# A change to a kernel

A Trainium2 kernel in Tile. Each change is traced through the code before it is run; then its result is given, and at the end why.

## The inputs

From the reference program:

~~~python
D_MODEL = 1024
BATCH = 1
SEQ = 1024
DEPTH = 1
DEC_BATCH = 1
DEC_SEQ = 1024
PAST_LEN = 128
HEAD_DIM = 64
N_HEADS_A = D_MODEL // (2 * HEAD_DIM)
N_HEADS_B = D_MODEL // (2 * HEAD_DIM)
N_KV_B = N_HEADS_B // 4
WIDTH_A = N_HEADS_A * HEAD_DIM
WIDTH_B = N_HEADS_B * HEAD_DIM
MIX_WIDTH = WIDTH_A + WIDTH_B
KV_WIDTH_B = N_KV_B * HEAD_DIM
IN_COLS = 3 * WIDTH_A + WIDTH_B + 2 * KV_WIDTH_B
IN_SPLITS = (WIDTH_A, 2 * WIDTH_A, 3 * WIDTH_A, 3 * WIDTH_A + WIDTH_B, 3 * WIDTH_A + WIDTH_B + KV_WIDTH_B)
DILATED_PATTERNS = ((128, 1), (512, 4), (2048, 16))
N_MEM = 256
N_HEADS_MEM = 4
HEAD_DIM_MEM = D_MODEL // N_HEADS_MEM
D_FF = 2816
CONV_W = 3
GRID_W = 64
ROPE_THETA = 10000.0
Q_BLOCK = 128
LN_EPS = 1e-5
RMS_EPS = 1e-6
kernel_name = 'hybrid_dilated_axial_gqa_encoder'
_first_inputs = setup_inputs
_narrow_inputs = setup_inputs
~~~

The reference program's inputs, by name, type and shape:

~~~text
x_prompt: float32 [1, 1024, 1024]
x_sample: float32 [1, 1024, 1024]
mem_prompt: float32 [1, 256, 1024]
mem_sample: float32 [1, 256, 1024]
w_in: float32 [1, 1024, 2304]
q_norm_g: float32 [1, 64]
k_norm_g: float32 [1, 64]
out_norm_a: float32 [1, 512]
out_norm_b: float32 [1, 512]
w_o: float32 [1, 1024, 1024]
ln1_g: float32 [1, 1024]
ln1_b: float32 [1, 1024]
wc_q: float32 [1, 1024, 1024]
wc_k: float32 [1, 1024, 1024]
wc_v: float32 [1, 1024, 1024]
wc_o: float32 [1, 1024, 1024]
ln2_g: float32 [1, 1024]
ln2_b: float32 [1, 1024]
w_up: float32 [1, 1024, 5632]
conv_w: float32 [1, 3, 2816]
conv_b: float32 [1, 2816]
w_down: float32 [1, 2816, 1024]
ln3_g: float32 [1, 1024]
ln3_b: float32 [1, 1024]
~~~

## The kernel

This version passes the check below. Parts that the changes do not touch are left out, as marked.

~~~python
import itertools
import math
from contextlib import ExitStack
import numpy as np
import concourse.bass as bass
import concourse.tile as tile
from concourse import mybir
F32 = mybir.dt.float32
F32R = mybir.dt.float32r
AF = mybir.ActivationFunctionType
ALU = mybir.AluOpType
X = mybir.AxisListType.X
D = 1024
T = 1024
NT = 8
NMEM = 256
DFF = 2816
NFF = DFF // 128
ALPHA = 2.0 ** 0.25
LN_EPS = 1e-5
RMS_EPS = 1e-6
BIG = 1.0e30
def _angles(pos, dim):
    inv = np.float32(10000.0) ** (-np.arange(0, dim, 2, dtype=np.float32) / np.float32(dim))
    ang = pos.astype(np.float32)[:, None] * inv.astype(np.float32)[None, :]
    return np.cos(ang).astype(np.float32), np.sin(ang).astype(np.float32)
# ... lines 27 to 57 left out
def bcast_rows(ap, n):
    return bass.AP(tensor=ap.tensor, offset=ap.offset, ap=[[0, 128], [1, n]])
class Trunk:
    def __init__(self, ctx, tc, a, taps=None):
        self.ctx, self.tc, self.nc, self.a = ctx, tc, tc.nc, a
        self.taps = taps or {}
        nc = self.nc
        P = lambda name, bufs=1, **k: ctx.enter_context(tc.tile_pool(name=name, bufs=bufs, **k))
        self.dram = P("dram", 1, space=bass.MemoryType.DRAM)
        self.const = P("const")
        self.resid = P("resid", 2, side="right")
        self.raw = P("raw", 3, side="right")
        self.small = P("small", 4, side="right")
        self.psum = P("psum", 2, space=bass.MemoryType.PSUM)
        self.flip = 0
    def pA(self):
        return self.psum.tile([128, 1024], F32, name="pS")
    def at_slot(self, i, shape):
        return self.slots[i].tile(shape, F32R, name="t8")
    def wtile(self, name="cs"):
        return self.wk.tile([128, 512], F32, name=name)
    def pT(self):
        return self.psum.tile([128, 512], F32, name="pT")
    def pO(self):
        return self.psum.tile([128, 512], F32, name="pO")
    def pB(self):
        self.flip ^= 1
        return self.pT() if self.flip else self.pO()
    def copy(self, out, in_, scale=None):
        if scale is None:
            self.nc.scalar.activation(out, in_, AF.Copy)
        else:
            self.nc.scalar.activation(out, in_, AF.Copy, scale=scale)
    def split(self, hi, lo, src):
        self.copy(hi, src)
        self.dve_mark = self.nc.vector.tensor_sub(lo, src, hi.bitcast(F32))
    def hsplit(self, hi, lo, src):
        self.wsplit(hi, lo, src, True)
    def wsplit(self, hi, lo, raw, act=False, dve=False):
        nc = self.nc
        if act:
            self.copy(hi, raw)
        else:
            nc.gpsimd.tensor_scalar(hi, raw, 1.0, 0.0, op0=ALU.mult, op1=ALU.add)
        return (nc.vector if dve else nc.gpsimd).tensor_sub(lo, raw, hi.bitcast(F32))
    def mm3(self, out, sh, sl, mh, ml, start, stop):
        mm = self.nc.tensor.matmul
        mm(out, sh, mh, start=start, stop=False)
        mm(out, sh, ml, start=False, stop=False)
        mm(out, sl, mh, start=False, stop=stop)
    def dma(self, out, in_, more=False):
        with ExitStack() as es:
            for i in ([self.sp_last] if self.sp_last else []) + ([self.hold.pop(0)] if self.hold and not more else []):
                es.enter_context(self.tc.issue_after(i.ins))
            self.sp_last = self.nc.sync.dma_start(out, in_)
    def rpow(self, out, ms):
        self.nc.gpsimd.tensor_tensor(out, ms, self.neghalf[:, :1].to_broadcast(list(ms.shape)), op=ALU.pow)
    def constants(self):
        nc, a, const = self.nc, self.a, self.const
        self.ident = const.tile([128, 128], F32, name="ident")
        nc.scalar.dma_start(self.ident, a["ident"])
        self.ln2c = const.tile([128, 2, 8], F32, name="ln2c")
        nc.scalar.dma_start(self.ln2c, a["ln2c"])
        self.neghalf = const.tile([128, 1], F32, name="neghalf")
        nc.vector.memset(self.neghalf, -0.5)
    def conv_constants(self):
        nc, a, const = self.nc, self.a, self.const
        cw = const.tile([128, 128], F32, name="cw")
        nc.vector.memset(cw, 0.0)
        for j in range(3):
            nc.sync.dma_start(cw[j * NFF:(j + 1) * NFF], a["conv_w"][0, j].rearrange("(f c) -> f c", c=128))
        nc.sync.dma_start(cw[3 * NFF:4 * NFF], a["conv_b"][0].rearrange("(f c) -> f c", c=128))
        p = self.pB()
        nc.tensor.transpose(p[:, :128], cw, self.ident)
        self.cwt = const.tile([128, 4, NFF], F32, name="cwt")
        nc.vector.tensor_copy(self.cwt.rearrange("p j f -> p (j f)"), p[:, :4 * NFF])
    def mem_in(self, xl):
        nc, a = self.nc, self.a
        mm = [self.resid.tile([128, 2, 2, 2, 512], F32R, name="mT", tag="res") for _ in range(2)]
        self.mT = mT = [mm[i // 2][:, i % 2] for i in range(4)]
        for i in range(4):
            m = xl.tile([128, 2, 512], F32, name="xt")
            nc.sync.dma_start(m, a["memT"][:, 2 * i:2 * i + 2])
            self.split(mT[i][:, :, 0], mT[i][:, :, 1], m)
    def cross_prep(self, G, U):
        nc, a, tc = self.nc, self.a, self.tc
        with ExitStack() as es:
            P = lambda name, bufs, side="left": es.enter_context(
                tc.tile_pool(name=name, bufs=bufs, side=side, reuse_waits="tile"))
# ... lines 147 to 152 left out
            def colblock(w, dt):
                r = self.raw.tile([128, 8, 128], F32, name="raw")
                nc.sync.dma_start(r, a[w][0].rearrange("(k p) c -> p k c", p=128)[:, :, dt * 128:(dt + 1) * 128])
                return r
            def proj(w, dt, scale):
                r = colblock(w, dt)
                t = next(wp).tile([128, 2, 8, 128], F32R, name="wcs")
# ... lines 160 to 164 left out
                o = kp.tile([128, 2, 512], F32R, name="kvT")
# ... lines 166 to 169 left out
            for h in range(4):
                kt, wq = [], []
                for d in range(2):
                    dt = 2 * h + d
                    kt.append(proj("wc_k", dt, -0.0625))
                    r = self.raw.tile([128, D], F32, name="raw")
                    self.marks.append(nc.sync.dma_start(r, a["wc_qT"][dt * 128:(dt + 1) * 128]))
                    t = next(wp).tile([128, 2, 1024], F32R, name="wcs")
                    self.split(t[:, 0], t[:, 1], r)
                    wq.append(t)
                for k in range(8):
# ... lines 181 to 184 left out
                    o = ev.tile([128, 512], F32, name="gev", tag="cev")
# ... lines 186 to 192 left out
            for h in range(4):
                vt, wo = [], []
                for d in range(2):
                    dt = 2 * h + d
                    vt.append(proj("wc_v", dt, 1.0))
                    r = self.raw.tile([128, D], F32, name="raw")
                    self.marks.append(nc.sync.dma_start(r, a["wc_o"][0, dt * 128:(dt + 1) * 128]))
                    t = next(wp).tile([128, 2, 1024], F32R, name="wcs")
                    self.wsplit(t[:, 0], t[:, 1], r)
                    wo.append(t)
                for g in range(2):
                    for mt in range(2):
                        c = slice(g * 256 + mt * 128, g * 256 + mt * 128 + 128)
                        for n in range(2):
# ... lines 207 to 211 left out
                            o = ev.tile([128, 512], F32, name="uev", tag="cev")
# ... lines 213 to 216 left out
                            self.last_out = nc.sync.dma_start(U[g][n, h * 2 + mt], o)
    def transpose_to(self, t8, k0, src, n):
        nc = self.nc
        p = self.pA()
        for k in range(n):
            nc.tensor.transpose(p[:, k * 128:(k + 1) * 128], src[:, k * 128:(k + 1) * 128], self.ident)
        v = p[:, :n * 128].rearrange("p (k c) -> p k c", k=n)
        self.split(t8[:, 0, k0:k0 + n], t8[:, 1, k0:k0 + n], v)
    def wload(self, src, n=512, fast=0, kps=range(4), after=None, tiles=None):
        out = []
        for kp in kps:
            r = self.raw.tile([128, 2, n], F32, name="raw")
            with self.tc.issue_after(after.ins) if after else ExitStack():
                self.w_dma = self.nc.sync.dma_start(r, src(kp))
            t = tiles[kp] if tiles else self.wts.tile([128, 2, 2, n], F32R, name="wts")
            self.wsplit(t[:, :, 0], t[:, :, 1], r, fast > 0, fast > 1 or (fast == 1 and kp % 2 == 0))
            out.append(t)
        return out
    def gemm(self, out, t8, w, ks=range(8)):
        for k in ks:
            wk = w[k // 2]
            self.mm3(out, t8[:, 0, k], t8[:, 1, k], wk[:, k % 2, 0], wk[:, k % 2, 1], k == 0, k == 7)
    def phase_in(self, g, S, tabd):
# ... lines 240 to 243 left out
        P = lambda name, bufs=1, side="right": es.enter_context(
            self.tc.tile_pool(name=name, bufs=bufs, side=side, reuse_waits="tile"))
        xl, tabp, wk, vs, t1p = P("xl", 2, "left"), [P("tab0"), P("tab1")], P("rope", 2), P("vs", 3), P("t1p", 4)
        xT = []
        def x_in(ct):
            xt = xl.tile([128, 8, 128], F32, name="xt")
            t8 = self.t8.tile([128, 2, 8, 128], F32R, name="t8")
# ... lines 251 to 261 left out
        tabs = [tabp[i].tile([128, 4, 8, 64], F32, name="tabs") for i in range(2)]
        def load_tabs():
            for i in range(2):
                if g:
                    nc.sync.dma_start(tabs[i], tabd[:, 4 * i:4 * i + 4])
                    continue
                with self.tc.issue_after(self.w_dma.ins):
                    for j in range(0, 4, 2):
                        nc.sync.dma_start(tabs[i][:, j:j + 2], a["tabs"][:, 4 * i + j:4 * i + j + 2])
        def gain_tabs():
            for q, gn in ((0, "q_norm_g"), (1, "k_norm_g")):
                gt = tabp[1].tile([128, 64], F32, name=f"gt{q}")
# ... lines 274 to 285 left out
        def rope(p, nh, ct, tab, half):
            nb = 64 // (2 * half)
            pv = p.rearrange("p (h b s e) -> p h b s e", h=nh, b=nb, s=2)
            t1 = t1p.tile([128, 512], F32, name="t1")[:, :nh * 64]
            t2 = wk.tile([128, 512], F32, name="t2")[:, :nh * 64]
# ... lines 291 to 301 left out
        def headnorm(p, t1, nh):
            sq = wk.tile([128, 512], F32, name="t2")[:, :nh * 64]
            nc.scalar.activation(sq, p, AF.Square)
            ss = self.small.tile([128, 8], F32, name="ss")[:, :nh]
            nc.vector.reduce_sum(ss, sq.rearrange("p (h e) -> p h e", h=nh), axis=X)
            nc.vector.tensor_scalar(ss, ss, 1.0 / 64, RMS_EPS, op0=ALU.mult, op1=ALU.add)
            self.rpow(ss, ss)
            tv = t1.rearrange("p (h e) -> p h e", h=nh)
            nc.gpsimd.tensor_mul(tv, tv, ss[:, :, None].to_broadcast([128, nh, 64]))
        def va_out(p, ct):
            v = t1p.tile([128, 512], F32, name="t1")
            self.copy(v, p)
            for m in range(2):
                d = S["va"][ct * 128 + 64 * m:ct * 128 + 64 * m + 64].rearrange("(r l) c -> l r c", r=4)
                nc.sync.dma_start(d, v[64 * m:64 * m + 64])
        def vb_out(p, ct):
            v = vs.tile([128, 2, 2, 64], F32R, name="vs1", bufs=3)
            self.split(v[:, :, 0], v[:, :, 1], p.rearrange("p (h e) -> p h e", h=2))
            nc.sync.dma_start(S["vb"][ct * 128:(ct + 1) * 128], v.bitcast(F32))
        def qk_out(t1, n, dst, ct, perm):
# ... lines 322 to 325 left out
            v = vs.tile([128, 2, n, 128], F32R, name=f"vs{n}", bufs=2 if n > 1 else 3)
# ... lines 327 to 335 left out
        todo = []
        for ch in range(5):
# ... lines 338 to 359 left out
            elif ch == 4 and g:
                w4 = self.resid.tile([128, 4, 2, 2, 256], F32R, name="res")
# ... lines 362 to 395 left out
    def attention(self, g, S):
        nc, a = self.nc, self.a
        es = ExitStack()
        P = lambda name, bufs=1: es.enter_context(
            self.tc.tile_pool(name=name, bufs=bufs, reuse_waits="tile"))
# ... lines 401 to 411 left out
        turn = {}
        def slot(pools):
            i = turn[id(pools)] = turn.get(id(pools), -1) + 1
            return pools[i % len(pools)]
# ... lines 416 to 419 left out
        phase = mk.tile([128, 2, 256], F32, name="phase")
        band = mk2.tile([128, 3, 256], F32, name="band")
        gain = {}
        def gain_loads():
            for nme in ("out_norm_a", "out_norm_b"):
                gain[nme] = gn.tile([128, 512], F32, name=nme)
                self.dma(gain[nme], bcast_rows(a[nme], 512))
        o1s = self.resid.tile([128, 8, 512], F32, name="res")
        o2s = self.resid.tile([128, 8, 512], F32, name="res")
        st1 = stp.tile([128, 8, 2, 8], F32, name="st1")
        st2 = stp.tile([128, 8, 2, 8], F32, name="st2")
        def q_load(src, h, i):
            q = qp[i].tile([128, 1024], F32R, name="qst")
            for l in range(2):
                self.dma(q[64 * l:64 * l + 64].bitcast(F32), src[64 * (h % 2):64 * (h % 2) + 64, l, h // 2], l == 1)
            return q
        def k_load(src, h, i):
            k = kp[i].tile([128, 2, 1024], F32R, name="kst")
            for u in range(2):
                self.dma(k[64 * u:64 * u + 64].bitcast(F32), src[64 * (h % 2):64 * (h % 2) + 64, :, h // 2])
            return k
        def psplit(hi, lo, p, pool):
            if pool:
                r = op.tile([128, 512], F32, name="praw")
                self.copy(r, p)
                r = r.rearrange("p (a c) -> p a c", a=4)
                self.pool_mark = self.wsplit(hi, lo, r)
            else:
                self.split(hi, lo, p.rearrange("p (a c) -> p a c", a=4))
        hd = {}
        def a_loads(h):
# ... lines 451 to 453 left out
            e["qc"] = qcp.tile([128, 4, 256], F32R, name="qc")
# ... lines 455 to 463 left out
            e["v1"] = slot(v1p).tile([128, 8, 128], F32, name="v1")
            self.dma(e["v1"], S["vc"][:, hs].rearrange("(n p) c -> p n c", p=128))
            v2 = e["v2"] = slot(v2p).tile([128, 11, 128], F32, name="v2")
# ... lines 467 to 470 left out
        def a_unit(h, kind, u):
            e = {}
            def qk():
# ... lines 474 to 488 left out
                s = e["s"] = sp.tile([128, 4, 256], F32, name="s")
# ... lines 490 to 500 left out
            def tp():
                s = e["s"]
                pt = e["pt"] = ptp.tile([128, 4, 2, 128], F32, name="pta", tag="pt")
# ... lines 504 to 528 left out
            def pv2():
                pass
            return qk, tp, pv1, pv2
        cmb = {}
        def combine_head():
            o1v = S["o1"].rearrange("(l r) c -> l r c", r=4)
            s1v = S["s1"].rearrange("(l r) c -> l r c", r=4)
            for b in range(2):
                nc.sync.dma_start(s1v[b * 128:(b + 1) * 128], st1[:, b:8:2].rearrange("p t s h -> p t (s h)"))
                nc.sync.dma_start(o1v[b * 128:(b + 1) * 128], o1s[:, b:8:2])
            st1n = stp.tile([128, 8, 2, 8], F32, name="st1n")
            nc.sync.dma_start(st1n.rearrange("p t s h -> p t (s h)"), S["s1"].rearrange("(t p) c -> p t c", p=128))
            cmb["st1n"] = st1n
        def combine_weights():
            st1n = cmb["st1n"]
            mn, w1, w2, dd, t = (stp.tile([128, 8, 8], F32, name=n) for n in ("mn", "w1", "w2", "dd", "t"))
# ... lines 545 to 556 left out
        def rmsnorm(o, gn):
            self.rmsnorm(o, gn, nm.tile([128, 512], F32, name="rsq"), sm.tile([128, 1], F32, name="rss"))
        def combine(ct):
            o1 = nm.tile([128, 512], F32, name="o1n")
            nc.sync.dma_start(o1, S["o1"][ct * 128:(ct + 1) * 128])
            v1_ = o1.rearrange("p (h e) -> p h e", h=8)
            v2_ = o2s[:, ct].rearrange("p (h e) -> p h e", h=8)
            with self.tc.issue_after(self.pool_mark.ins), self.tc.issue_after(self.dve_mark.ins):
                combine_rows(ct, o1, v1_, v2_)
        def combine_rows(ct, o1, v1_, v2_):
            nc.gpsimd.tensor_mul(v1_, v1_, cmb["w1"][:, ct, :, None].to_broadcast([128, 8, 64]))
            nc.vector.tensor_mul(v2_, v2_, cmb["w2"][:, ct, :, None].to_broadcast([128, 8, 64]))
            nc.gpsimd.tensor_add(o2s[:, ct], o2s[:, ct], o1)
            rmsnorm(o2s[:, ct], gain["out_norm_a"])
        bd = {}
        def b_loads(kv):
            if kv == 0:
                bd["v"] = slot(v2p).tile([128, 8, 2, 128], F32R, name="v2")
                self.dma(bd["v"].bitcast(F32), S["vb"].rearrange("(t p) h u e -> p t h (u e)", p=128))
                bd["ob"] = self.resid.tile([128, 8, 512], F32, name="res")
            bd["ks", kv] = k_load(S["kb"], kv, 2 * kv)
        def b_q(h):
            bd["qs", h] = q_load(S["qb"], h, (h + 2) % 8)
        def b_unit(cp, h, cc):
            ct = 2 * cp + cc
            key = (cp, h)
            def qk():
                q, ks = bd["qs", h], bd["ks", h // 4]
                if cc == 0:
                    bd["den", key] = sm.tile([128, 2], F32, name="den")
# ... lines 587 to 592 left out
                mn = sm.tile([128, 1], F32, name="mn")
                nc.vector.tensor_reduce(mn, p, axis=X, op=ALU.min)
                s = bd["s", ct, h] = sp.tile([128, 1024], F32, name="s")
                nc.scalar.activation(s, p, AF.Exp, bias=mn, scale=-1.0, accum_out=bd["den", key][:, cc:cc + 1])
            def tp():
                s = bd.pop(("s", ct, h))
                if cc == 0:
                    bd["pt", key] = [ptp.tile([128, 8, 2, 128], F32R, name="ptb", tag="pt") for _ in range(2)]
                hi, lo = bd["pt", key]
                for half in range(2):
                    p = self.pT()
                    for c in range(4):
                        k = half * 4 + c
                        nc.tensor.transpose(p[:, c * 128:(c + 1) * 128], s[:, k * 128:(k + 1) * 128], self.ident)
                    kk = slice(half * 4, half * 4 + 4)
                    psplit(hi[:, kk, cc], lo[:, kk, cc], p, half == 1 and (cp, h) < (3, 5))
            def pv1():
                if cc == 0:
                    return
                hl = bd.pop(("pt", key))
                po = self.pO()
                for k in range(8):
                    for l in range(2):
                        nc.tensor.matmul(po[:, :256], bd["v"][:, k, h // 4], hl[l][:, k].rearrange("p a b -> p (a b)"),
                                         start=k == 0 and l == 0, stop=k == 7 and l == 1)
                ot = bd["ot", key] = op.tile([128, 2, 256], F32, name="ot")
                self.copy(ot[:64, 1], po[64:, :256])
                nc.vector.tensor_add(ot[:64, 0], po[:64, :256], ot[:64, 1])
            def pv2():
# ... lines 622 to 624 left out
                rd = sm.tile([128, 2], F32, name="rd")
# ... lines 626 to 638 left out
        def at(i, f, *args):
            hooks.setdefault(i, []).append((f, args))
# ... lines 641 to 651 left out
        for ct in range(NT):
# ... lines 653 to 670 left out
    def rmsnorm(self, o, gn, sq, ss):
        nc = self.nc
        nc.scalar.activation(sq, o, AF.Square, accum_out=ss)
        nc.vector.tensor_scalar(ss, ss, 1.0 / 512, RMS_EPS, op0=ALU.mult, op1=ALU.add)
        self.rpow(ss, ss)
        nc.vector.scalar_tensor_tensor(o, o, ss, gn, op0=ALU.mult, op1=ALU.mult)
    def ln_load(self, i):
        nc, a = self.nc, self.a
        g = self.lnp.tile([128, D], F32, name="lng")
        b = self.lnp.tile([128, D], F32, name="lnb")
        nc.sync.dma_start(g, bcast_rows(a[f"ln{i}_g"], D))
        nc.sync.dma_start(b, bcast_rows(a[f"ln{i}_b"], D))
        return g, b
    def layernorm(self, y, gb, cut=0):
        nc = self.nc
        mv = self.small.tile([128, 2], F32, name="bmv")
        rs = self.small.tile([128, 2], F32, name="brs")
        st = self.small.tile([128, 2, 6], F32, name="bst")
        for j in range(2):
            nc.vector.bn_stats(st[:, j], y[:, j * 512:(j + 1) * 512])
        nc.vector.bn_aggr(mv, st)
        nc.vector.tensor_scalar_add(rs[:, 0:1], mv[:, 1:2], LN_EPS)
        self.rpow(rs[:, 0:1], rs[:, 0:1])
        l, r = slice(0, cut), slice(cut, D)
        if cut:
            nc.vector.scalar_tensor_tensor(y[:, l], y[:, l], mv[:, 0:1], gb[0][:, l],
                                           op0=ALU.subtract, op1=ALU.mult)
        nc.vector.tensor_scalar(rs[:, 1:2], mv[:, 0:1], rs[:, 0:1], -1.0, op0=ALU.mult, op1=ALU.mult)
        nc.scalar.activation(y[:, r], y[:, r], AF.Identity, bias=rs[:, 1:2], scale=rs[:, 0:1])
        last = nc.gpsimd.tensor_mul(y[:, r], y[:, r], gb[0][:, r])
        if cut:
            last = nc.gpsimd.tensor_add(y[:, r], y[:, r], gb[1][:, r])
            nc.vector.scalar_tensor_tensor(y[:, l], y[:, l], rs[:, 0:1], gb[1][:, l], op0=ALU.mult, op1=ALU.add)
        else:
            nc.vector.tensor_add(y, y, gb[1])
        return last
    def standardize(self, out, y, st):
        nc = self.nc
        mv = self.small.tile([128, 2], F32, name="bmv")
        rs = self.small.tile([128, 2], F32, name="brs")
        nc.vector.bn_aggr(mv, st)
        nc.vector.tensor_scalar_add(rs[:, 0:1], mv[:, 1:2], LN_EPS)
        self.rpow(rs[:, 0:1], rs[:, 0:1])
        nc.vector.tensor_scalar(rs[:, 1:2], mv[:, 0:1], rs[:, 0:1], -1.0, op0=ALU.mult, op1=ALU.mult)
        nc.scalar.activation(out, y, AF.Identity, bias=rs[:, 1:2], scale=rs[:, 0:1])
    def phase_mid(self, g, S, o2s, ob, G, U, yD):
        nc, a = self.nc, self.a
        es = ExitStack()
        P = lambda name, bufs=1: es.enter_context(
            self.tc.tile_pool(name=name, bufs=bufs, side="right", reuse_waits="tile"))
        esl = ExitStack()
        self.lnp = esl.enter_context(self.tc.tile_pool(name="lnp", bufs=1, side="right", reuse_waits="tile"))
# ... lines 723 to 725 left out
        gain = self.raw.tile([128, 512], F32, name="raw")
        self.dma(gain, bcast_rows(a["out_norm_b"], 512))
        gb = self.ln_load(1)
        mT = []
        def m_t(ct):
            if ct >= NT - 2:
                self.rmsnorm(ob[:, ct], gain, wtile(),
                             self.small.tile([128, 1], F32, name="rss"))
            t8 = self.at_slot(len(mT), [128, 2, 8, 128])
            self.transpose_to(t8, 0, o2s[:, ct], 4)
            self.transpose_to(t8, 4, ob[:, ct], 4)
            mT.append(t8)
        for ct in range(2):
            m_t(ct)
        y = [self.resid.tile([128, 4, D], F32, name="res") for _ in range(2)]
        yt = lambda ct: y[ct // 4][:, ct % 4]
        x1T = []
        after = []
# ... lines 744 to 765 left out
        def btile(i):
            bt[i] = [self.at_slot(j, [128, 4, 512]) for j in home[i]]
        def block(i, j, src, pool=False):
            c = slice(j * 128, j * 128 + 128)
            (self.hsplit if pool else self.split)(bt[i][0][:, :, c], bt[i][1][:, :, c], src.rearrange("p (k t) -> p k t", k=4))
# ... lines 771 to 773 left out
        def sums(j):
            add, sub = [(nc.vector if j > 1 else nc.gpsimd).__getattribute__(o) for o in ("tensor_add", "tensor_sub")]
            b11, b21, b12, b22 = rawq(0, 0, j), rawq(1, 0, j), rawq(0, 1, j), rawq(1, 1, j)
            t3, t2, t1 = [wtile(n) for n in ("cs", "xr", "cs")]
            t4 = wtile("xr") if j else self.mx.tile([128, 512], F32, name="t4")
# ... lines 779 to 789 left out
        def late(i, bs):
            btile(i)
            for b in bs:
                block(i, b, kept.pop() if i == 4 else rawq(*quarter[i], b), i == 3)
        def x2t(ct, xs, p=None):
            p = self.pA() if p is None else p
            for k in range(8):
                nc.tensor.transpose(p[:, k * 128:(k + 1) * 128], xs[:, k * 128:(k + 1) * 128], self.ident)
            for k in range(8):
                o, i = yt(ct)[:, k * 128:(k + 1) * 128], p[:, k * 128:(k + 1) * 128]
                if k > 3:
                    nc.vector.tensor_scalar(o, i, self.ln2c[:, 0, k:k + 1], self.ln2c[:, 1, k:k + 1],
                                            op0=ALU.mult, op1=ALU.add)
                else:
                    nc.scalar.activation(o, i, AF.Identity, bias=self.ln2c[:, 1, k:k + 1],
                                         scale=self.ln2c[:, 0, k:k + 1])
            j = ct // 2
            if ct % 2 == 0:
                if j == 3:
                    block(1, 3, rawq(0, 0, 3))
                    block(2, 3, rawq(1, 0, 3))
                return
            if j == 0:
                for i in (6, 7, 5):
                    btile(i)
            if j == 1:
                late(4, (0,))
            sums(j)
            if j == 2:
                late(1, (0, 1, 2))
            if j == 3:
                block(3, 3, rawq(1, 1, 3))
        todo = [(self.transpose_to, (x1T[c], 0, yt(c), 8)) for c in after]
        def drain(keep):
            while len(todo) > keep:
                f, args = todo.pop(0)
                f(*args)
        pT = [[], []]
        for n in range(2):
            w = self.wload(lambda kp: G[g][n, 2 * kp:2 * kp + 2].rearrange("k p c -> p k c"), fast=1)
            for ct in range(NT):
# ... lines 831 to 835 left out
                mn = self.small.tile([128, 2], F32, name="cmn")
                nc.vector.tensor_reduce(mn, p.rearrange("p (h k) -> p h k", h=2), axis=X, op=ALU.min)
                s = wtile()
                den = self.small.tile([128, 2], F32, name="cden")
# ... lines 840 to 849 left out
        for n in range(2):
            tiles = [self.at_slot(10 + kp, [128, 2, 2, 512]) for kp in range(2)] if n == 0 else []
            tiles += [self.wts.tile([128, 2, 2, 512], F32R, name="wts") for _ in range(4 - len(tiles))]
            wu.append(self.wload(lambda kp: U[g][n, 2 * kp:2 * kp + 2].rearrange("k p c -> p k c"), fast=1,
                                 tiles=tiles))
        st = {}
        for n, ct in [(n, ct) for j in range(NT // 2) for n in range(2) for ct in (2 * j, 2 * j + 1)]:
            if n == 0:
                st[ct] = self.small.tile([128, 2, 6], F32, name="bst")
# ... lines 859 to 873 left out
            if n == 1:
                xs = self.raw.tile([128, D], F32, name="raw")
# ... lines 876 to 881 left out
    def up_sums(self, f, temps):
        nc = self.nc
        w_up = self.a["w_up"][0].rearrange("(k p) c -> p k c", p=128)
        raw = []
        for col in (f * 128, DFF + f * 128):
            r = self.raw.tile([128, 8, 128], F32, name="raw")
            nc.sync.dma_start(r, w_up[:, :, col:col + 128])
            raw.append(r)
        a11, a12, a21, a22 = raw[0][:, :4], raw[0][:, 4:], raw[1][:, :4], raw[1][:, 4:]
        s1, s2, s3 = [t.rearrange("p (k c) -> p k c", k=4) for t in temps]
# ... lines 892 to 895 left out
    def up_sums0(self):
        self.spare = []
        self.sums0 = self.up_sums(0, [self.mx.tile([128, 512], F32, name=f"s{i}") for i in range(3)])
    def up_weights(self, f, dve=(6, 7, 5, 3)):
        src = self.up_sums(f, [self.wtile(n) for n in ("cs", "xr", "cs")]) if f else self.sums0
        w = {}
        for i in (6, 1, 7, 5, 2, 4, 3):
            if i == 3:
                src[3] = self.wtile("xr").rearrange("p (k c) -> p k c", k=4)
                self.nc.gpsimd.tensor_sub(src[3], src[2], src[6])
            if not self.spare:
                t = self.wts.tile([128, 2, 2, 4, 128], F32R, name="wts")
                self.spare.extend([t[:, 0], t[:, 1]])
            w[i] = self.spare.pop(0)
            self.wsplit(w[i][:, 0], w[i][:, 1], src[i], True, i in dve)
        return w
    def ffn_up(self, B, todo, hD):
        nc, a = self.nc, self.a
        es = ExitStack()
        P = lambda name, bufs=1: es.enter_context(
            self.tc.tile_pool(name=name, bufs=bufs, side="right", reuse_waits="tile"))
        dp = P("ffd", 2)
        ORDER = (6, 1, 7, 5, 2, 4, 3)
# ... lines 919 to 921 left out
        def begin(f):
            e = Tile_()
            e.w = ready.pop(0)
            u = self.resid.tile([128, 4096], F32, name="res") if f < 2 else sets[f % 2]
            if f < 2:
                sets.append(u)
            e.c, e.v = u[:, :T], u[:, T:2 * T]
            e.s1, e.u2, e.u3 = [u[:, 2 * T + 512 * i:2 * T + 512 * i + 512] for i in range(3)]
            if f == 0:
                pair.extend([self.pA(), self.pA()])
            p = pair[f] if f < 2 else self.pA()
            e.bank = {1: p[:, :512], 6: p[:, 512:], 7: self.pT(), 5: self.pO()}
            for i, j in ((2, 1), (4, 7), (3, 5)):
                e.bank[i] = e.bank[j]
            return e
        sets, pair = [], []
        def prod(e, i, hf=None):
            cs = slice(0, 512) if hf is None else slice(256 * hf, 256 * hf + 256)
            w, b, p = e.w[i], B[i], e.bank[i][:, cs]
            for k in range(4):
                for x, l in ((0, 0), (0, 1), (1, 0)):
                    nc.tensor.matmul(p, w[:, x, k], b[l][:, k, cs], start=i in (1, 6, 7, 5) and k + x + l == 0,
                                     stop=k == 3 and x == 1, skip_group_check=True)
            q = lambda t: t[:, cs].rearrange("p (j t) -> p j t", t=128)
            js = slice(0, 4) if hf is None else slice(2 * hf, 2 * hf + 2)
            half = lambda t, o: t.rearrange("p (j o t) -> p j o t", j=4, o=2)[:, js, o]
            add = nc.vector.tensor_add
            if i == 1:
                self.copy(e.s1[:, cs], p)
            if i == (6 if hf == 1 else 1):
                add(e.u2[:, cs], e.s1[:, cs], e.bank[6][:, cs])
            if i == (1 if hf == 0 else 7):
                add(e.u3[:, cs], e.u2[:, cs], e.bank[7][:, cs])
            if i == (1 if hf == 0 else 5):
                add(half(e.v, 1), q(e.u3), q(e.bank[5]))
            if i == 2:
                self.copy(half(e.c, 0), q(e.bank[2]))
            elif i == 4:
                add(half(e.v, 0), q(e.u2), q(e.bank[4]))
            elif i == 3:
                add(half(e.c, 1), q(e.u2), q(e.bank[3]))
        def end(e, f):
            c, v = e.c, e.v
            d = dp.tile([128, T], F32, name="d")
            cw = lambda j: self.cwt[:, j, f:f + 1]
            nc.scalar.activation(d, c, AF.Identity, bias=cw(3), scale=cw(1))
            nc.vector.scalar_tensor_tensor(d[:, 1:], c[:, :T - 1], cw(0), d[:, 1:], op0=ALU.mult, op1=ALU.add)
            nc.vector.scalar_tensor_tensor(d[:, :T - 1], c[:, 1:], cw(2), d[:, :T - 1], op0=ALU.mult, op1=ALU.add)
            nc.scalar.activation(d, d, AF.Gelu)
            nc.vector.tensor_mul(d, d, v)
            nc.sync.dma_start(hD[f], d)
        def x2t():
            if todo:
                fn, args = todo.pop(0)
                fn(*args, pair[1])
        self.hs, self.wd = [], []
        last = None
        ready = [weights(0, (6, 1, 7, 5, 2, 4, 3))]
        for f in range(NFF):
            e = begin(f)
            if f == 0:
# ... lines 983 to 987 left out
                x2t()
                ready.append(weights(1))
                for i in (1, 6, 7, 5, 2, 4, 3):
                    prod(e, i, 1)
            else:
                for i in ORDER:
                    prod(e, i)
                    if last and i == 7:
                        end(*last)
                    if i == 5 and f < NFF - 1:
                        ready.append(weights(f + 1))
                    if f == NFF - 1 and i in (7, 5, 2):
                        self.h_in(hD)
                        if i != 2:
                            self.wd_in(0)
# ... lines 1003 to 1005 left out
    def h_in(self, hD):
        f = len(self.hs)
        r = self.raw.tile([128, T], F32, name="raw")
        self.nc.sync.dma_start(r, hD[f])
        h = self.at_slot((12, 13, 4, 8, 0, 1, 2, 6, 10, 11, 3, 7, 5, 9, 12, 13, 4, 6, 10, 11, 3, 7)[f], [128, 2, T])
        self.split(h[:, 0], h[:, 1], r)
        self.hs.append(h)
    def wd_in(self, n, slot=None):
        f = 2 * len(self.wd)
        r = self.raw.tile([128, 2, 512], F32, name="raw")
        self.nc.sync.dma_start(r, self.a["w_down"][0][f * 128:(f + 2) * 128, n * 512:(n + 1) * 512]
                               .rearrange("(j p) c -> p j c", p=128))
        t = self.at_slot(slot, [128, 2, 2, 512]) if slot else self.wts.tile([128, 2, 2, 512], F32R, name="wts")
        self.wsplit(t[:, :, 0], t[:, :, 1], r)
        self.wd.append(t)
    def ffn_down(self, B, yD, hD, out):
        nc, a = self.nc, self.a
        es = ExitStack()
        self.lnp = es.enter_context(self.tc.tile_pool(name="lnp", bufs=1, side="right", reuse_waits="tile"))
        gb = self.ln_load(2)
        y = [self.resid.tile([128, 4, D], F32, name="res") for _ in range(2)]
        for i in range(2):
            nc.sync.dma_start(y[i], yD[4 * i:4 * i + 4].rearrange("c p d -> p c d"))
        yt = lambda ct: y[ct // 4][:, ct % 4]
        K0 = 12
        hs = self.hs
        def mm(p, f, ct, w, start, stop):
            cs = slice(ct * 128, ct * 128 + 128)
            h, t = hs[f], w[f // 2]
            self.mm3(p, h[:, 0, cs], h[:, 1, cs], t[:, f % 2, 0], t[:, f % 2, 1], start, stop)
        def evac(p, ct, n, first):
            v = yt(ct)[:, n * 512:(n + 1) * 512]
            if first:
                nc.vector.scalar_tensor_tensor(v, v, ALPHA, p, op0=ALU.mult, op1=ALU.add)
            else:
                nc.vector.tensor_add(v, v, p)
        for lo, hi, n in ((0, K0, 0), (0, K0, 1), (K0, NFF, 0)):
            bank = []
            for _ in range(2):
                p = self.pA()
                bank += [p[:, :512], p[:, 512:], self.pT(), self.pO()]
            if (lo, n) != (0, 0):
                self.wd = [None] * (lo // 2)
            for f in range(lo, hi):
                if lo == n == 0 and 2 <= f < 2 + NT:
                    v = yt(f - 2)
                    nc.vector.tensor_mul(v, v, gb[0])
                    nc.vector.tensor_add(v, v, gb[1])
                if f % 2 == 0 and f // 2 >= len(self.wd):
                    self.wd_in(n)
                if n == 0:
                    while len(hs) <= f:
                        self.h_in(hD)
                elif len(hs) < NFF - 1 and len(hs) - 12 <= f - (3 if f > 4 else 0) and not 4 < f < 8:
                    self.h_in(hD)
                for ct in range(NT):
                    mm(bank[ct], f, ct, self.wd, f == lo, f == hi - 1)
            for ct in range(NT):
                evac(bank[ct], ct, n, lo == 0)
        gb = self.ln_load(3)
        self.wd = [None] * (K0 // 2)
        for f in range(K0, NFF, 2):
            self.wd_in(1, 2 if f == NFF - 2 else None)
        for ct in range(NT):
            p = self.pB()
            for f in range(K0, NFF):
                mm(p, f, ct, self.wd, f == K0, f == NFF - 1)
            evac(p, ct, 1, False)
            self.layernorm(yt(ct), gb, 896 if ct >= NT - 2 else 0)
            nc.scalar.dma_start(out[ct * 128:(ct + 1) * 128], yt(ct))
        es.close()
    def run(self, stages=None):
        nc, tc, a = self.nc, self.tc, self.a
        self.constants()
        dt = lambda name, shape: self.dram.tile(shape, F32, name=name)
        G = [dt(f"G{g}", [2, 8, 128, 512]) for g in range(2)]
        U = [dt(f"U{g}", [2, 8, 128, 512]) for g in range(2)]
        tabd = dt("tabd", [128, NT, 8, 64])
        stages = stages or ("in", "prep", "att", "mid", "ffn")
        dumps = {"G0": G[0], "U0": U[0]}
        for g in range(2):
            S = {"qa": dt(f"qa{g}", [128, 2, 4, T]), "ka": dt(f"ka{g}", [128, 2, 4, T]),
                 "va": dt(f"va{g}", [T, 512]), "vc": dt(f"vc{g}", [T, 512]), "vb": dt(f"vb{g}", [T, 2, 2, 64]),
                 "qb": dt(f"qb{g}", [128, 2, 4, T]), "kb": dt(f"kb{g}", [128, 2, 1, T]),
                 "o1": dt(f"o1{g}", [T, 512]), "s1": dt(f"s1{g}", [T, 16])}
            dumps.update({k + str(g): v for k, v in S.items()})
            def gemm_pools(es, n8):
                P = lambda name, bufs, side="left": es.enter_context(
                    tc.tile_pool(name=name, bufs=bufs, side=side, reuse_waits="tile"))
                self.wts = P("wts", 6)
                if n8 == 8:
                    self.t8 = P("t8", n8)
                else:
                    self.slots = [P(f"t8_{i}", 1) for i in range(n8)]
                    self.wk = P("wk", 2, "right")
            with ExitStack() as es:
                gemm_pools(es, 8)
                if "in" in stages:
                    self.phase_in(g, S, tabd)
            if g == 0 and "prep" in stages:
                self.cross_prep(G, U)
            if "att" in stages:
                o2s, ob = self.attention(g, S)
                if "oa" in self.taps:
                    nc.sync.dma_start(self.taps["oa"].rearrange("(t p) c -> p t c", p=128), o2s)
                    nc.sync.dma_start(self.taps["ob"].rearrange("(t p) c -> p t c", p=128), ob)
            with ExitStack() as es:
                gemm_pools(es, 14)
                if "mid" in stages:
                    yD, hD = dt(f"yD{g}", [NT, 128, D]), dt(f"hD{g}", [NFF, 128, T])
                    B, todo = self.phase_mid(g, S, o2s, ob, G, U, yD)
                if "ffn" in stages:
                    self.ffn_up(B, todo, hD)
                    self.ffn_down(B, yD, hD, a["out0" if g == 0 else "out1"])
            if stages[-1] != "ffn":
                break
        for k, v in self.taps.items():
            if k in dumps:
                nc.sync.dma_start(v, dumps[k])
def trunk(tc, aps, taps=None, stages=None):
    with ExitStack() as ctx:
        Trunk(ctx, tc, aps, taps).run(stages)
_INS = ["x_prompt", "x_sample", "mem_prompt", "mem_sample", "w_in", "q_norm_g", "k_norm_g", "out_norm_a", "out_norm_b",
        "w_o", "ln1_g", "ln1_b", "wc_q", "wc_k", "wc_v", "wc_o", "ln2_g", "ln2_b", "w_up", "conv_w", "conv_b",
        "w_down", "ln3_g", "ln3_b"]
def kernel(**inputs):
    import concourse.bacc as _bacc
# ... lines 1133 to 1143 left out
    aps = {n: nc.dram_tensor(n, v.shape, mybir.dt.from_np(v.dtype), kind="ExternalInput").ap()
           for n, v in arrays.items()}
    for i in range(2):
        aps[f"out{i}"] = nc.dram_tensor(f"out{i}", (T, D), F32, kind="ExternalOutput").ap()
# ... lines 1148 to 1152 left out
~~~

## The check

Each version is built for the chip and then run in the instruction-level simulator with its race detector on. The run must end, and the outputs must be finite and agree with the reference within bounds. A version can fail by a data race, a semaphore race, a deadlock, NaN or inf, wrong values, a read of memory that it has not written, or a refusal by the build. The simulator fills memory that was never written with NaN and refuses most reads of bytes that still belong to an earlier tile. Tile gives a tile its slot at its first write; tiles of one tag take their slots in the order in which the code first writes them, while other ready work may be reordered; a deadlock over slots is found when the kernel is built.

## Change 1, to the kernel above

~~~diff
--- before.py
+++ after.py
@@ -681,12 +681,13 @@
         nc.sync.dma_start(g, bcast_rows(a[f"ln{i}_g"], D))
         nc.sync.dma_start(b, bcast_rows(a[f"ln{i}_b"], D))
         return g, b
-    def layernorm(self, y, gb, cut=0):
+    def layernorm(self, y, gb, cut=0, st=None):
         nc = self.nc
         mv = self.small.tile([128, 2], F32, name="bmv")
         rs = self.small.tile([128, 2], F32, name="brs")
-        st = self.small.tile([128, 2, 6], F32, name="bst")
-        for j in range(2):
+        js = (0,) if st is not None else (0, 1)
+        st = self.small.tile([128, 2, 6], F32, name="bst") if st is None else st
+        for j in js:
             nc.vector.bn_stats(st[:, j], y[:, j * 512:(j + 1) * 512])
         nc.vector.bn_aggr(mv, st)
         nc.vector.tensor_scalar_add(rs[:, 0:1], mv[:, 1:2], LN_EPS)
@@ -909,7 +910,7 @@
             w[i] = self.spare.pop(0)
             self.wsplit(w[i][:, 0], w[i][:, 1], src[i], True, i in dve)
         return w
-    def ffn_up(self, B, todo, hD):
+    def ffn_up(self, g, B, todo, hD, hS, wD):
         nc, a = self.nc, self.a
         es = ExitStack()
         P = lambda name, bufs=1: es.enter_context(
@@ -934,7 +935,7 @@
             for i, j in ((2, 1), (4, 7), (3, 5)):
                 e.bank[i] = e.bank[j]
             return e
-        sets, pair = [], []
+        sets, pair, ds = [], [], []
         def prod(e, i, hf=None):
             cs = slice(0, 512) if hf is None else slice(256 * hf, 256 * hf + 256)
             w, b, p = e.w[i], B[i], e.bank[i][:, cs]
@@ -969,12 +970,26 @@
             nc.vector.scalar_tensor_tensor(d[:, :T - 1], c[:, 1:], cw(2), d[:, :T - 1], op0=ALU.mult, op1=ALU.add)
             nc.scalar.activation(d, d, AF.Gelu)
             nc.vector.tensor_mul(d, d, v)
-            nc.sync.dma_start(hD[f], d)
+            ds.append(d)
+            if f % 2:
+                j, (d0, d1) = f // 2, ds
+                ds.clear()
+                a11, a21, a12, a22 = d0[:, :512], d0[:, 512:], d1[:, :512], d1[:, 512:]
+                s1, s2, s4 = sets[1][:, 3584:], sets[0][:, 3584:], e.u3
+                nc.gpsimd.tensor_add(s1, a21, a22)
+                nc.sync.dma_start(hD[j, 1], d1)
+                nc.gpsimd.tensor_sub(a21, a11, a21)
+                nc.sync.dma_start(hD[j, 0], d0)
+                nc.vector.tensor_sub(s2, s1, a11)
+                nc.vector.tensor_sub(s4, a12, s2)
+                for i, t in enumerate((s1, s2, s4)):
+                    nc.sync.dma_start(hS[j, i], t)
         def x2t():
             if todo:
                 fn, args = todo.pop(0)
                 fn(*args, pair[1])
-        self.hs, self.wd = [], []
+        self.ds, self.dr = [], []
+        self.down_src(hD, hS, wD)
         last = None
         ready = [weights(0, (6, 1, 7, 5, 2, 4, 3))]
         for f in range(NFF):
@@ -996,29 +1011,60 @@
                         end(*last)
                     if i == 5 and f < NFF - 1:
                         ready.append(weights(f + 1))
-                    if f == NFF - 1 and i in (7, 5, 2):
-                        self.h_in(hD)
-                        if i != 2:
-                            self.wd_in(0)
+                    if i == 5 and g == 0 and f % 2:
+                        self.down_sums(f // 2, wD)
+                    if f == NFF - 1 and i in (7, 5, 2, 4, 3):
+                        self.d_in(g)
             last = (e, f)
         end(*last)
         es.close()
-    def h_in(self, hD):
-        f = len(self.hs)
-        r = self.raw.tile([128, T], F32, name="raw")
-        self.nc.sync.dma_start(r, hD[f])
-        h = self.at_slot((12, 13, 4, 8, 0, 1, 2, 6, 10, 11, 3, 7, 5, 9, 12, 13, 4, 6, 10, 11, 3, 7)[f], [128, 2, T])
-        self.split(h[:, 0], h[:, 1], r)
-        self.hs.append(h)
-    def wd_in(self, n, slot=None):
-        f = 2 * len(self.wd)
-        r = self.raw.tile([128, 2, 512], F32, name="raw")
-        self.nc.sync.dma_start(r, self.a["w_down"][0][f * 128:(f + 2) * 128, n * 512:(n + 1) * 512]
-                               .rearrange("(j p) c -> p j c", p=128))
-        t = self.at_slot(slot, [128, 2, 2, 512]) if slot else self.wts.tile([128, 2, 2, 512], F32R, name="wts")
-        self.wsplit(t[:, :, 0], t[:, :, 1], r)
-        self.wd.append(t)
-    def ffn_down(self, B, yD, hD, out):
+    SEVEN = (1, 2, 6, 5, 7, 3, 4)
+    NK = NFF // 2
+    def down_src(self, hD, hS, wD):
+        w = self.a["w_down"][0].rearrange("(j o p) c -> p j o c", p=128, o=2)
+        l, r = slice(0, 512), slice(512, D)
+        hv, sv, tv = [t.rearrange("j i p c -> p j i c") for t in (hD, hS, wD)]
+        self.hsrc = {1: hv[:, :, 0, l], 2: hv[:, :, 1, l], 6: sv[:, :, 1], 5: sv[:, :, 0],
+                     7: hv[:, :, 0, r], 3: sv[:, :, 2], 4: hv[:, :, 1, r]}
+        self.wsrc = {1: w[:, :, 0, l], 2: w[:, :, 1, l], 6: tv[:, :, 1, r], 5: tv[:, :, 0, l],
+                     7: tv[:, :, 0, r], 3: w[:, :, 1, r], 4: tv[:, :, 1, l]}
+    def down_sums(self, j, wD):
+        nc = self.nc
+        r = []
+        for o in range(2):
+            t = self.raw.tile([128, D], F32, name="raw")
+            nc.sync.dma_start(t, self.a["w_down"][0][(2 * j + o) * 128:(2 * j + o + 1) * 128])
+            r.append(t)
+        b11, b12, b21, b22 = r[0][:, :512], r[0][:, 512:], r[1][:, :512], r[1][:, 512:]
+        nc.gpsimd.tensor_sub(b11, b12, b11)
+        nc.gpsimd.tensor_sub(b12, b22, b12)
+        nc.sync.dma_start(wD[j, 0], r[0])
+        nc.gpsimd.tensor_sub(b22, b22, b11)
+        nc.gpsimd.tensor_sub(b21, b21, b22)
+        nc.sync.dma_start(wD[j, 1], r[1])
+    def d_in(self, g):
+        nc = self.nc
+        s = len(self.ds)
+        m, k = divmod(s, self.NK)
+        i = self.SEVEN[m]
+        if not self.dr:
+            n = 1 if s < 5 else min(2, self.NK - k)
+            if s < 5:
+                r = self.raw.tile([128, 1, 2, 512], F32, name="raw")
+            else:
+                r = self.wts.tile([128, 2, 2, 512], F32, name="wts")
+            for x, src in enumerate((self.hsrc[i], self.wsrc[i])):
+                nc.sync.dma_start(r[:, :n, x], src[:, k:k + n])
+            self.dr = [r[:, x] for x in range(n)]
+        r = self.dr.pop(0)
+        ring = (12, 13, 4, 6, 10, 11, 3, 7, 5, 9) + ((8, 0, 1, 2) if g else ())
+        first = (12, 13, 4, 8, 0, 1, 2, 6, 10, 11, 3, 7, 5, 9)
+        t = self.at_slot(first[s] if s < 14 else ring[(s - 14) % len(ring)], [128, 2, 2, 512])
+        self.copy(t[:, 0], r)
+        for x, e in enumerate((nc.gpsimd, nc.vector)):
+            e.tensor_sub(t[:, 1, x], r[:, x], t[:, 0, x].bitcast(F32))
+        self.ds.append(t)
+    def ffn_down(self, g, yD, out):
         nc, a = self.nc, self.a
         es = ExitStack()
         self.lnp = es.enter_context(self.tc.tile_pool(name="lnp", bufs=1, side="right", reuse_waits="tile"))
@@ -1027,52 +1073,63 @@
         for i in range(2):
             nc.sync.dma_start(y[i], yD[4 * i:4 * i + 4].rearrange("c p d -> p c d"))
         yt = lambda ct: y[ct // 4][:, ct % 4]
-        K0 = 12
-        hs = self.hs
-        def mm(p, f, ct, w, start, stop):
-            cs = slice(ct * 128, ct * 128 + 128)
-            h, t = hs[f], w[f // 2]
-            self.mm3(p, h[:, 0, cs], h[:, 1, cs], t[:, f % 2, 0], t[:, f % 2, 1], start, stop)
-        def evac(p, ct, n, first):
+        pa = [self.pA() for _ in range(2)]
+        sets = [[p[:, n * 512:n * 512 + 512] for p in pa for n in range(2)],
+                [self.pT(), self.pO(), self.pT(), self.pO()]]
+        goal = {1: (0, 0, True), 2: (0, 0, False), 6: (0, 1, True), 5: (1, 1, True), 7: (1, 1, False),
+                3: (0, 1, False), 4: (1, 0, True)}
+        stats = {}
+        def mm(p, m, k, q):
+            i, t = self.SEVEN[m], self.ds[m * self.NK + k]
+            c = slice(q * 128, q * 128 + 128)
+            for x, l in ((0, 0), (0, 1), (1, 0)):
+                nc.tensor.matmul(p, t[:, x, 0, c], t[:, l, 1], start=i in (1, 2, 5) and k + x + l == 0,
+                                 stop=k == self.NK - 1 and x == 1, skip_group_check=True)
+        def evac(i, q, p):
+            th, n, first = goal[i]
+            ct = 4 * th + q
             v = yt(ct)[:, n * 512:(n + 1) * 512]
             if first:
                 nc.vector.scalar_tensor_tensor(v, v, ALPHA, p, op0=ALU.mult, op1=ALU.add)
             else:
                 nc.vector.tensor_add(v, v, p)
-        for lo, hi, n in ((0, K0, 0), (0, K0, 1), (K0, NFF, 0)):
-            bank = []
-            for _ in range(2):
-                p = self.pA()
-                bank += [p[:, :512], p[:, 512:], self.pT(), self.pO()]
-            if (lo, n) != (0, 0):
-                self.wd = [None] * (lo // 2)
-            for f in range(lo, hi):
-                if lo == n == 0 and 2 <= f < 2 + NT:
-                    v = yt(f - 2)
+            if i == 7:
+                stats[ct] = self.small.tile([128, 2, 6], F32, name="bst")
+                nc.vector.bn_stats(stats[ct][:, 1], v)
+        def finish(ct):
+            self.layernorm(yt(ct), gb, 896 if g and ct >= NT - 2 else 0, stats.get(ct))
+            nc.scalar.dma_start(out[ct * 128:(ct + 1) * 128], yt(ct))
+        for m, i in enumerate(self.SEVEN):
+            bank = sets[m % 2]
+            if i == 4:
+                gb = self.ln_load(3)
+                if g:
+                    while len(self.ds) < 7 * self.NK:
+                        self.d_in(g)
+                    for q in range(4):
+                        for k in range(self.NK):
+                            mm(bank[q], m, k, q)
+                        finish(q)
+                        evac(i, q, bank[q])
+                        finish(4 + q)
+                    break
+            for k in range(self.NK):
+                s = m * self.NK + k
+                while len(self.ds) < min(s + 7, 7 * self.NK):
+                    self.d_in(g)
+                if m < 2 and 2 <= k < 6:
+                    v = yt(4 * m + k - 2)
                     nc.vector.tensor_mul(v, v, gb[0])
                     nc.vector.tensor_add(v, v, gb[1])
-                if f % 2 == 0 and f // 2 >= len(self.wd):
-                    self.wd_in(n)
-                if n == 0:
-                    while len(hs) <= f:
-                        self.h_in(hD)
-                elif len(hs) < NFF - 1 and len(hs) - 12 <= f - (3 if f > 4 else 0) and not 4 < f < 8:
-                    self.h_in(hD)
-                for ct in range(NT):
-                    mm(bank[ct], f, ct, self.wd, f == lo, f == hi - 1)
-            for ct in range(NT):
-                evac(bank[ct], ct, n, lo == 0)
-        gb = self.ln_load(3)
-        self.wd = [None] * (K0 // 2)
-        for f in range(K0, NFF, 2):
-            self.wd_in(1, 2 if f == NFF - 2 else None)
-        for ct in range(NT):
-            p = self.pB()
-            for f in range(K0, NFF):
-                mm(p, f, ct, self.wd, f == K0, f == NFF - 1)
-            evac(p, ct, 1, False)
-            self.layernorm(yt(ct), gb, 896 if ct >= NT - 2 else 0)
-            nc.scalar.dma_start(out[ct * 128:(ct + 1) * 128], yt(ct))
+                if i == 4 and k % 2 and k < 8:
+                    finish(k // 2)
+                for q in range(4):
+                    mm(bank[q], m, k, q)
+            for q in range(4):
+                evac(i, q, bank[q])
+        if not g:
+            for q in range(4):
+                finish(4 + q)
         es.close()
     def run(self, stages=None):
         nc, tc, a = self.nc, self.tc, self.a
@@ -1081,6 +1138,7 @@
         G = [dt(f"G{g}", [2, 8, 128, 512]) for g in range(2)]
         U = [dt(f"U{g}", [2, 8, 128, 512]) for g in range(2)]
         tabd = dt("tabd", [128, NT, 8, 64])
+        wD = dt("wD", [NFF // 2, 2, 128, D])
         stages = stages or ("in", "prep", "att", "mid", "ffn")
         dumps = {"G0": G[0], "U0": U[0]}
         for g in range(2):
@@ -1112,11 +1170,12 @@
             with ExitStack() as es:
                 gemm_pools(es, 14)
                 if "mid" in stages:
-                    yD, hD = dt(f"yD{g}", [NT, 128, D]), dt(f"hD{g}", [NFF, 128, T])
+                    yD = dt(f"yD{g}", [NT, 128, D])
+                    hD, hS = dt(f"hD{g}", [NFF // 2, 2, 128, T]), dt(f"hS{g}", [NFF // 2, 3, 128, 512])
                     B, todo = self.phase_mid(g, S, o2s, ob, G, U, yD)
                 if "ffn" in stages:
-                    self.ffn_up(B, todo, hD)
-                    self.ffn_down(B, yD, hD, a["out0" if g == 0 else "out1"])
+                    self.ffn_up(g, B, todo, hD, hS, wD)
+                    self.ffn_down(g, yD, a["out0" if g == 0 else "out1"])
             if stages[-1] != "ffn":
                 break
         for k, v in self.taps.items():
~~~

### Trace

1. Hunks in order.
 - `layernorm` gains `st=None`. If a tile is given, only half 0 gets `bn_stats`; otherwise a tile is taken from `self.small`, name `bst`.
 - `ffn_up` takes `g, hS, wD`. `end` gathers two `d` tiles (pool `ffd`, 2 slots), forms S-sums in the last 512 columns of both `sets` tiles and in `e.u3`, and stores to `hD[j]`, `hS[j]`.
 - `down_src`, `down_sums` and `d_in` replace `h_in` and `wd_in`. They use tags `raw`, `wts`, the 14 `t8` slots and DRAM `wD`.
 - `ffn_down` becomes seven products over two sets of four PSUM banks, with `stats` tiles named `bst` and a nested `finish`.
 - `run` adds `wD` [11,2,128,1024], `hD` [11,2,128,1024] and `hS` [11,3,128,512].

2. Algebra on the h side. `d0` is an even f and `d1` an odd f, so a11|a21 are token halves of d0 and a12|a22 of d1. `s1` = a21+a22; then a21 becomes a11-a21; `s2` = s1-a11; `s4` = a12-s2. `hsrc` maps 1:a11, 2:a12, 6:s2, 5:s1, 7:a11-a21, 3:s4, 4:a22. Does `ds.clear()` lose d0 and d1? `j, (d0, d1) = f // 2, ds` unpacks them first, so no.

3. Algebra on the w side. `b11` becomes T1 = b12-b11, `b12` becomes T3 = b22-b12 (b12 still original), `b22` becomes T2 = b22-T1, `b21` becomes b21-T2 = -T4. Stored as wD[j,0] = T1|T3 and wD[j,1] = -T4|T2. `wsrc` picks 6:T2, 5:T1, 7:T3, 3:b22, 4:-T4, 1:b11, 2:b21. These are Winograd's operands, with P4's sign carried in -T4.

4. Scratch in `end`. c, v, s1, u2, u3 occupy columns 0 to 3584 of 4096, so `3584:` is free in both sets. `e.u3` for f odd was last read by `add(half(e.v, 1), q(e.u3), ...)` during the same f, and set 1 is next used at f+2. The last trip, `end(*last)` with f=21, gives j=10. All 11 rows get written.

5. `d_in` indices. s=0..4 use one `raw` tile each, [128,1,2,512] = 4 KiB, equal to the other raw tiles. s=5 has k=5, n=2, then k=7 and k=9; s=11 starts m=1 with k=0 and ends at k=10 with n=1, where only `r[:, 0]` is filled and `self.dr` holds only that one. s=76 is m=6, k=10. The calls in f=21 read k=0..4 of a11, stored when odd f of at most 9 ended, so the rows exist. `wD` is filled by `down_sums(f // 2, wD)` for f=1,3,...,21 with g=0, before any product 6, 5, 7 or 4 reads it; g=1 rereads it.

6. Slots of `t8`. The lookahead keeps at most seven tiles beyond the one in use. The g=0 ring has ten slots: s=14 returns to slot 12 (s=0) and s=24 to slot 12 again, when s=14 has been consumed. The contents of B in slots 8 and 0 depend on `home`, which is left out; a copy waiting there waits for `prod` matmuls that need no later `d_in` tile.

7. PSUM. Two `pA` tiles give four banks, two pT and two pO the other four, all eight once. Set 0 runs products 1, 6, 7, 4; set 1 runs 2, 5, 3. `start=i in (1, 2, 5) and k + x + l == 0` clears each full bank on the first matmul only. Set 0 holds P1, then P1+P6, then +P7, then -P4. Set 1 holds P2, then P5, then P5+P3. The Trainium skill's PSUM page says a matmul without the first flag adds where the bit is set and that a synchronised read mid-group is allowed. `goal` gives C11=P1+P2, C12=(P1+P6)+(P5+P3), C22=P5+(P1+P6+P7), C21=that sum-P4. The values are right.

8. Does each y row get the scale before its first evac? m=0 trips k=2..5 cover rows 0..3, read by evac of 1; m=1 covers rows 4..7, first read by evac of 5 at m=3. The `gb` for layer 3 is loaded at m=6, and `finish` reads the enclosing name after that. Closed.

9. Are the `stats` halves right? At evac of 7, column half n=1 of rows 4..7 is final (P5 then U3), and `bn_stats(stats[ct][:, 1], v)` follows the add. Half 0 comes from `layernorm` with `js = (0,)`. The values hold.

10. How many slots does tag `bst` have? `self.small = P("small", 4, side="right")`: four. The evac of 7 takes four tiles, `stats[4]`, `stats[5]`, `stats[6]`, `stats[7]`, each first written at m=4. Their last accessor is `bn_aggr(mv, st)` inside `finish(4)` to `finish(7)`. So from m=4 every `bst` slot is held until those calls.

11. Who asks for a fifth `bst`? For g=0, at m=6, `if i == 4 and k % 2 and k < 8: finish(k // 2)` runs `finish(0)` at k=1, `finish(1)` at k=3, and so on. For ct=0 `stats.get(0)` is None, so `layernorm` evaluates `self.small.tile([128, 2, 6], F32, name="bst")`: the same pool and tag. Its first write, `bn_stats(st[:, 0], ...)`, needs a slot, and the first to come free is that of `stats[4]`.

12. Can `finish(4)` run ahead to free it? Its matmuls and evac do not need `finish(0)`, so the data of row 4 can become ready, and its half-0 `bn_stats` writes an already placed tile. The release, however, needs `bn_aggr(mv, st)`, whose output is row 4's `bmv` tile. Tag `bmv` is first written in code order: rows 0, 1, 2, 3, then 4. Row 0's `bmv` is first written by `bn_aggr` on row 0's `bst`, which has no slot. The chain is therefore: row 0 `bst` waits for release of `stats[4]`; that waits for row 4's `bn_aggr`; that waits for row 0's `bmv`; that waits for row 0's `bst`. Tag `brs` is bound the same way.

13. Could an older `bst` tile be what is recycled instead? Earlier `bst` tiles of `phase_mid` were released before, and the four stats tiles already took those slots; nothing else of that tag ends between m=4 and m=6. The waits for `stats[5]` to `stats[7]` fare no better, since their `finish` calls come even later. The g=1 branch also calls `finish(q)` before `finish(4 + q)`, so it has the same chain.

14. Remaining place: `down_sums` adds two `raw` tiles on odd f with three slots. Each is released by its own DMA out after four gpsimd subtractions, with no wait on a tile later than these two. No second fault appears there.

15. Weighing. The arithmetic, banks and DRAM round trips hold. The one fault is a certain one: four `bst` slots are all held by tiles whose release lies behind a fifth tile of that tag, through the code-order rule on `bmv`. It does not depend on a schedule and is met while slots are assigned, before any run. The forecast is a slot deadlock found by the build, first in g=0's `ffn_down`.

Verdict before the run: it deadlocks (chance of passing: 5 in 100).

### Result

The version deadlocked.

~~~text
DeadlockException: Deadlock detected!
Tile bst_14314 (needed by I-14315, InstBNStats from kernel.py::691) is waiting for a slot of tag 'bst' (without tag= or offset=, a tile's tag is its name) of pool 'small' (bufs=4); all of that tag's slots are held by bst_14076, bst_14079, bst_14082, bst_14085.
Tile pO_14986 (needed by I-14987, InstMatmult from kernel.py::105) is waiting for a slot of tag 'pO' (without tag= or offset=, a tile's tag is its name) of pool 'psum' (bufs=2); all of that tag's slots are held by pO_14806, pO_14886.
Tile pT_15026 (needed by I-15027, InstMatmult from kernel.py::105) is waiting for a slot of tag 'pT' (without tag= or offset=, a tile's tag is its name) of pool 'psum' (bufs=2); all of that tag's slots are held by pT_14846, pT_14926.
Tile wts_15318 (needed by I-15319, InstTensorScalarPtr from kernel.py::101) is waiting for a slot of tag 'wts' (without tag= or offset=, a tile's tag is its name) of pool 'wts' (bufs=6); all of that tag's slots are held by wts_14968, wts_14973, wts_14978, wts_14983, wts_15308, wts_15313.
Tile raw_15585 (needed by I-15586, InstDMACopy from kernel.py::230) is waiting for a slot of tag 'raw' (without tag= or offset=, a tile's tag is its name) of pool 'raw' (bufs=3); all of that tag's slots are held by raw_15316, raw_15321, raw_15580.
If the tiles on a line above must be live at the same time, raise bufs= for their tag or give some of them another tag.
  line 1207, in kernel: with tile.TileContext(nc, schedule_with_timeline_sim=True) as tc:
~~~

## Trying a fix

Steps 10 to 12 found it: bst_14076, 14079, 14082 and 14085 are the four `stats` tiles, and bst_14314 is row 0's in `layernorm`, line 691. The stats need storage outside that tag; `wk`'s tag `cs`, idle throughout `ffn_down`, supplies it without new space.

~~~diff
--- before.py
+++ after.py
@@ -1080,4 +1080,5 @@
                 3: (0, 1, False), 4: (1, 0, True)}
         stats = {}
+        held = self.wk.tile([128, 4, 2, 6], F32, name="cs")
         def mm(p, m, k, q):
             i, t = self.SEVEN[m], self.ds[m * self.NK + k]
@@ -1095,5 +1096,5 @@
                 nc.vector.tensor_add(v, v, p)
             if i == 7:
-                stats[ct] = self.small.tile([128, 2, 6], F32, name="bst")
+                stats[ct] = held[:, q]
                 nc.vector.bn_stats(stats[ct][:, 1], v)
         def finish(ct):
~~~

Rows 4 to 7 share one 192-byte tile in a 2048-byte `cs` slot, so all four `bst` slots serve rows without held stats. The `bmv` order then has no cycle in either branch. The slot's earlier users belong to `ffn_up` and need nothing later. The pool `wk` now ends later, as `lnp` already does. The message's other waits look like consequences; a second fault hidden behind them is the main risk. Chance of passing: 80 in 100.

The patched version passed the check.

The run confirms the cure: with the stats outside `bst`, no slot deadlock remains, and the other waits were consequences. The two edits were only run together, and the patched version was not run on a chip. The early stats stay; one `cs` slot is held until `finish(7)`. "The slot's earlier users belong to `ffn_up`" is too narrow: `phase_mid` also takes `cs` tiles, through `wtile()`, though nothing there waits for later work.

## Why change 1 failed

The stated rule about first writes within a tag, together with the slot count in the code, decides the case: row 0's `bst` waits for a slot and so holds back row 0's `bmv`, which is written from it; row 4's `bmv` must come after that one, and its write is what would release `stats[4]`. Before the change, these lines were protected because `layernorm` kept no `bst` tile beyond one call in this phase.

On a chip. The build stops while the instructions are being ordered, so no program exists and nothing reaches a chip.

The trace in hindsight. The forecast was right. Steps 10 to 12 decided it. The message confirms the tag, the pool, the slot count and a waiting BNStats; the `bmv` link is not printed there and rests on the rule. In step 6 the returns to slot 12 at s=14 and s=24 are right, and what B holds in slots 8 and 0 rests on `home`, left out. Step 6 is false in "at most seven tiles beyond the one in use" for g=1: the bound `min(s + 7, 7 * self.NK)` gives six beyond, but the last product of g=1 has all eleven of its tiles loaded before its first matmul, ten beyond s=66, which its ring of fourteen slots can hold. Two slips change nothing: in step 1, `run` already made `hD`, and only its shape is new; in step 5, not every other `raw` tile is 4 KiB, since `gain` in `phase_mid` is `[128, 512]`, which is 2 KiB. Step 14 is false where it says that each DMA out follows four subtractions: `nc.sync.dma_start(wD[j, 0], r[0])` comes after two, and the third subtraction still reads `b11` of that tile; its conclusion stands. The patched version leaves `down_sums` and the arithmetic of steps 2 to 9 as they are, apart from where the stats of step 9 are kept, and it passed, which settles them in the simulator. The g=1 chain in step 13 was never seen by itself: the build stopped at g=0 first, and the patch removes both.

To carry over. When a change keeps tiles of a tag alive across later calls that take the same tag, count the held tiles against `bufs`, and check whether the work that releases them must wait, through its data or through the order of first writes in a tag that it shares, for a tile that finds no slot. Coming later in the code is not enough by itself, since ready work may be reordered.
